# A change to a kernel

A Trainium2 kernel in raw Bass. Each change is traced through the code before it is run; then its result is given, and at the end why.

## The inputs

From the reference program:

~~~python
D_MODEL = 1024
BATCH = 1
SEQ = 512
DEPTH = 1
MOBA_HEADS = 8
MOBA_HEAD_DIM = 64
MOBA_BLOCK = 256
MOBA_TOPK = 3
MOBA_Q_CHUNK = 32
GLA_HEADS = 4
GLA_DK = D_MODEL // 2 // GLA_HEADS
GLA_DV = D_MODEL // GLA_HEADS
GLA_GATE_RANK = 16
GLA_GATE_TAU = 16.0
GLA_CHUNK = 64
T5_BUCKETS = 32
T5_MAX_DIST = 128
D_FF = 4 * D_MODEL
EPS = 1e-6
MOBA_WIDTH = MOBA_HEADS * MOBA_HEAD_DIM
GLA_K_WIDTH = GLA_HEADS * GLA_DK
GLA_V_WIDTH = GLA_HEADS * GLA_DV
IN_SPLIT_SIZES = (MOBA_WIDTH, MOBA_WIDTH, MOBA_WIDTH,
                  GLA_K_WIDTH, GLA_K_WIDTH, GLA_V_WIDTH, GLA_GATE_RANK, GLA_V_WIDTH,
                  D_MODEL, D_MODEL)
IN_SPLIT_POINTS = tuple(sum(IN_SPLIT_SIZES[:i + 1]) for i in range(len(IN_SPLIT_SIZES) - 1))
D_IN = sum(IN_SPLIT_SIZES)
DEPTH_2 = 2
FOX_HEADS = 8
FOX_HEAD_DIM = 64
FOX_WIDTH = FOX_HEADS * FOX_HEAD_DIM
RET_HEADS = 4
RET_HEAD_DIM = 128
RET_WIDTH = RET_HEADS * RET_HEAD_DIM
MIX_WIDTH = FOX_WIDTH + RET_WIDTH
D_FF_2 = 4 * D_MODEL
def setup_inputs(seed=0):
    out = dict(first_inputs(seed))
    for name, value in second_inputs(seed + 1).items():
        if name != "x":
            out[name + "_2"] = value
    return out
def setup_inputs(seed=0):
    import zlib
    import numpy as np
    out = dict(_drawn_inputs(seed))
    spreads = {}
    factors = {'moba_q_norm_g': 8.0,
     'moba_k_norm_g': 8.0,
     'gla_gate_bias': 3.581,
     'gla_out_norm_g': 3.25,
     'ret_gn_g_2': 8.0}
    for name, (base, spread) in spreads.items():
        noise = np.random.default_rng([zlib.crc32(name.encode()), seed]).standard_normal(out[name].shape)
        drawn = base * np.exp(spread * noise) if base else spread * noise
        out[name] = jnp.asarray(drawn.astype(out[name].dtype))
    for name, factor in factors.items():
        out[name] = (out[name] * factor).astype(out[name].dtype)
    return out
~~~

## The kernel

This version passes the check below. Parts that the changes do not touch are left out, as marked.

~~~python
from contextlib import ExitStack
import numpy as np
import concourse.bass as bass
from concourse import mybir
F32 = mybir.dt.float32
F32R = mybir.dt.float32r
BF16 = mybir.dt.bfloat16
U32 = mybir.dt.uint32
ALU = mybir.AluOpType
ACT = mybir.ActivationFunctionType
AX = mybir.AxisListType
KB = 1024
S = 512
NEG = -1.0e30
C_ID, C_BLK, C_GM, C_CM, C_COS, C_SIN, C_DEC, C_OH, C_END = 0, 128, 256, 384, 512, 1024, 1536, 3584, 4224
V_G1, V_G2, V_MQ, V_MK, V_GB, V_GO, V_LN1G, V_LN1B, V_LN2G, V_LN2B, V_RG, V_BF, V_T5, V_END = (
# ... lines 17 to 38 left out
def flat(ws):
    out = []
    for w in ws:
# ... lines 42 to 45 left out
        else:
            out.append(w)
# ... lines 48 to 51 left out
class Queue:
    def __init__(self, sem):
        self.sem, self.ops, self.seen = sem, [], {}
    def op(self, fn, *waits, sem=None, inc=1, signal=True):
        need = {}
        for s, v in flat(waits):
            if v > self.seen.get(s, 0):
                need[s] = max(need.get(s, 0), v)
        self.seen.update(need)
        s = (sem or self.sem) if signal else None
        if s:
            s.n += inc
        self.ops.append((list(need.items()), fn, s, inc))
        return (s, s.n) if s else None
    def run(self, eng):
        for need, fn, s, inc in self.ops:
# ... lines 68 to 70 left out
            if s:
                ins.then_inc(s.h, inc)
def build(nc, xT, w_in, gate_up, w_bm, w_bg, w_out, w_up, w_down, w_in2, w_out2, w_ff1, w_ff2,
          consts, params, out, vrev, cneg):
    ctx = ExitStack()
    with ctx:
        base = -(-nc.sbuf_base // 64) * 64
        def at(name, off_kb, shape, dt=F32):
            return nc.alloc_sbuf_tensor_at(name, shape, dt, offset=base + int(off_kb * KB))
        def sem(name):
# ... lines 81 to 86 stand in the diff
        wl = [at(f"wl{i}", 32 + 4 * i, [128, 1024], F32R) for i in range(4)]
        for i, off in enumerate((54, 62, 84)):
            wh.append(at(f"wxh{i}", 111 + off, [128, 1024], F32R))
            wl.append(at(f"wxl{i}", 115 + off, [128, 1024], F32R))
        Phi, Plo = at("Phi", 48, [128, 8, S], F32R), at("Plo", 64, [128, 8, S], F32R)
        Qhi, Qlo = at("Qhi", 80, [128, 8, S], F32R), at("Qlo", 96, [128, 8, S], F32R)
        g0 = 112
# ... lines 94 to 97 left out
        prm = at("prm", g0 + 2.5, [128, V_END])
# ... lines 99 to 103 left out
        tB = at("tB", g0 + 7, [128, S])
# ... lines 105 to 107 left out
        ident, blk = cst[:, 0:128], cst[:, 128:256]
        epsc = rcol[:, 8:9]
        eps5 = rcol[:, 9:10]
        rtok = rcol[:, 0:4]
        banks = [ctx.enter_context(nc.psum_tensor(f"ps{i}", [128, 512], F32)) for i in range(8)]
        free = [None] * 8
        def done(*queues):
            return [(q.sem, q.sem.n) for q in queues]
        slabs, pieces = [], []
        def slab(src, k0, k1, c0, c1, kind):
            v = src.rearrange("(k p) c -> p k c", p=128)[:, k0:k1, c0:c1]
            nk, ncol = k1 - k0, c1 - c0
            cuts = {"T": [(0, nk, j, min(j + 128, ncol)) for j in range(0, ncol, 128)],
                    "V": [(j, j + 2, 0, ncol) for j in range(0, nk, 2)],
                    "B": [(0, nk, j, j + 256) for j in range(0, ncol, 256)]}[kind]
            n = len(slabs)
            slabs.append([(v, nk, ncol, 0)])
            for j, c in enumerate(cuts):
                pieces.append((n, 0, c, j == len(cuts) - 1))
        def pair_cols(src, j):
            v = src.rearrange("(k p) c -> p k c", p=128)
            n = len(slabs)
            slabs.append([(v[:, :, c:c + 128], 8, 128, o) for o, c in ((0, 128 * j), (1024, 512 + 128 * j))])
            pieces.append((n, 0, (0, 8, 0, 128), False))
            pieces.append((n, 1, (0, 8, 0, 128), True))
        def cols(src, c0, c1, k0=0, k1=8):
            for c in range(c0, c1, 256):
                slab(src, k0, k1, c, min(c + 256, c1), "T")
        def values(src, c0, c1):
            for c in range(c0, c1, 512):
                for k in (0, 4):
                    slab(src, k, k + 4, c, c + 512, "V")
# ... lines 140 to 175 left out
        st_landed, st_free = {}, [None, None]
        w_tok, w_free, slot = {}, [None] * 7, {}
        state = {"slab": 0, "prep": 0, "use": 0, "bank": 0, "ahead": 3}
        ring_free = [0, 1, 2, 3]
        def load_slab():
            n = state["slab"]
# ... lines 182 to 190 stand in the diff
                ring_free.append(u)
            state["ahead"] = 6
        def narrow():
            ring_free[:] = [u for u in ring_free if u < 4]
            state["ahead"] = 3
        def release(i, t):
            w_free[slot[i]] = t
            if slot[i] < 4 or state["ahead"] > 3:
                ring_free.append(slot[i])
        def prepare():
            i = state["prep"]
            if i == len(pieces) or not ring_free:
                return
            state["prep"] += 1
            u = slot[i] = ring_free.pop(0)
            n, part, (k0, k1, c0, c1), last = pieces[i]
            _, nk, ncol, o = slabs[n][part]
            src = stage[n % 2][:, o:o + nk * ncol].rearrange("p (k c) -> p k c", k=nk)[:, k0:k1, c0:c1]
            size = (k1 - k0) * (c1 - c0)
            m = c1 - c0
            if m <= 16:
                both = wh[u][:, 0:8 * (32 + m)].rearrange("p (k c) -> p k c", k=8)
# ... lines 213 to 221 stand in the diff
            if last:
                st_free[n % 2] = [t_hi, t_lo]
                load_slab()
        def piece(ahead=None):
            i = state["use"]
            state["use"] += 1
            most = max(state["prep"] + 1 + (i + 1) % 2, i + 1)
            while state["prep"] < min(i + (ahead or state["ahead"]), len(pieces), most) and ring_free:
                prepare()
            return i, w_tok[i]
        class Act:
            def __init__(self, hi, lo):
                self.hi, self.lo, self.t, self.free = hi, lo, [None] * 8, None
        P, Q = Act(Phi, Plo), Act(Qhi, Qlo)
        def product(o, w, k, c, x, kx, first, last, *waits, tok=slice(0, S), t_x=None):
            hi, lo, t_hi, t_lo = w
            PE.op(lambda e: e.matmul(o, hi[:, k, c], x.hi[:, kx, tok], start=first, stop=False),
                  t_hi, t_x or x.t[kx], list(waits), signal=False)
            PE.op(lambda e: e.matmul(o, hi[:, k, c], x.lo[:, kx, tok], start=False, stop=False), signal=False)
            return PE.op(lambda e: e.matmul(o, lo[:, k, c], x.hi[:, kx, tok], start=False, stop=last),
                         t_lo, sem=s_wpe, signal=last)
        def next_bank():
            b = state["bank"] % 4
            state["bank"] += 1
            return b
        def gemm(x, nk, evac):
            i, w = piece()
            width = w[0].shape[2]
            for c0 in range(0, width, 128):
                m = min(128, width - c0)
                b = next_bank()
                o = banks[b][0:m, :]
                for k in range(nk):
                    t = product(o, w, k, slice(c0, c0 + m), x, k, k == 0, k == nk - 1, free[b] if k == 0 else None)
                    tick()
                free[b] = evac(o, t)
            x.free = t
            release(i, t)
        def gemm_thin(x, dst, wait):
            i, (w, _, t_hi, t_lo) = piece()
            n, b = w.shape[2], next_bank()
            m = n - 32
            for k in range(8):
                for v in (x.hi, x.lo):
                    last = k == 7 and v is x.lo
                    t = PE.op(lambda e, k=k, v=v, last=last: e.matmul(
                        banks[b][0:n, :], w[:, k, :], v[:, k, :], start=(k == 0 and v is x.hi), stop=last),
                        t_hi, t_lo, x.t[k], free[b] if k == 0 else None, sem=s_wpe, signal=last)
# ... lines 270 to 272 left out
            t = V.op(lambda e: e.tensor_copy(dst, banks[b][32:n, :]), t, wait)
            free[b] = V.op(lambda e: e.tensor_tensor(dst, dst, banks[b][0:m, :], ALU.add), t)
            return free[b]
        def gemm_pair(x, evac0, evac1, order=range(8), between=None):
            two = [(piece(), next_bank()) for _ in range(2)]
            for n, k in enumerate(order):
# ... lines 279 to 281 left out
                        release(i, t)
                        x.free = t
                        free[b] = t
                    tick()
            if between:
                between()
# ... lines 288 to 297 stand in the diff
                        o = banks[b][:, :]
                        PE.op(lambda e, k=k, kk=kk, sl=sl, o=o, hi=hi: e.matmul(o, x.hi[:, kk, sl], hi[:, k, :],
                                                                                start=(kk == 0), stop=False),
                              t_hi, x.t[kk], free[b] if kk == 0 else None, signal=False)
                        PE.op(lambda e, k=k, kk=kk, sl=sl, o=o, hi=hi: e.matmul(o, x.lo[:, kk, sl], hi[:, k, :],
                                                                                start=False, stop=False), signal=False)
                        t = PE.op(lambda e, k=k, kk=kk, sl=sl, o=o, lo=lo: e.matmul(o, x.hi[:, kk, sl], lo[:, k, :],
# ... lines 305 to 307 left out
                    if q == 3:
                        free[b] = evac(n, banks[b][:, :], t)
# ... lines 310 to 312 left out
        def step_background():
            while background:
# ... lines 315 to 320 left out
        def after_ticks(n, f):
            pending.append([n, f])
        def tick():
# ... lines 324 to 329 left out
            while pace[1] >= 1.0:
# ... lines 331 to 342 left out
        def finish_background():
            while background:
                step_background()
        def split(x, k, src, t_src, sc=None, after=None):
            hi, lo = x.hi[:, k, :], x.lo[:, k, :]
            if sc is None:
                t1 = A.op(lambda e: e.activation(hi, src, ACT.Copy), t_src, x.free, after)
                t2 = V.op(lambda e: e.tensor_tensor(lo, src, hi.bitcast(F32), ALU.subtract), t1, t_src, x.free, after)
            else:
                t1 = A.op(lambda e: e.activation(hi, src, ACT.Copy, scale=sc), t_src, x.free, after)
                t2 = V.op(lambda e: e.scalar_tensor_tensor(out=lo, in0=src, scalar=sc, in1=hi.bitcast(F32),
                                                           op0=ALU.mult, op1=ALU.subtract), t1, t_src, x.free, after)
            x.t[k] = [t1, t2]
            return [t1, t2]
        s_c = [sem(f"s_load{i}") for i in range(14)]
        xv = xT.rearrange("(k p) t -> p k t", p=128)
        def load_x(k):
# ... lines 360 to 367 stand in the diff
        c2 = V.op(lambda e: e.memset(onec[:, :], 1.0 / 1024))
        c3 = V.op(lambda e: e.memset(onev[:, :], 1.0 / 256))
        c4 = V.op(lambda e: e.memset(epsc, 1e-6))
        c5 = V.op(lambda e: e.memset(eps5, 1e-5))
        t_cst = A.op(lambda e: e.dma_start(cst[:, :], consts[:, 0:256]), sem=s_c[5], inc=16)
        cm2 = at("cm2", g0 + 73, [128, 256])
        t_cm2 = A.op(lambda e: e.dma_start(cm2[:, :], consts[:, 256:512]), sem=s_c[11], inc=16)
        oh = at("oh", g0 + 66, [33, 640])
        t_oh = A.op(lambda e: e.dma_start(oh[:, :], consts[0:33, C_OH:C_OH + 640]), sem=s_c[6], inc=16)
        gup = at("gup", g0 + 92, [16, 512])
# ... lines 378 to 390 stand in the diff
            else:
                t_acc = V.op(lambda e, k=k: e.tensor_tensor(accq[:, :], accq[:, :], sq[k % 2][:, :], ALU.add),
                             t_s, t_acc)
            sq_free[k % 2] = t_acc
        t_xread = [t_s, t_acc, P.t[7]]
        t_maskf = V.op(lambda e: e.tensor_copy(maskf[:, :], cm2[:, 128:256]), t_cm2)
        c8 = V.op(lambda e: e.tensor_copy(gmask[:, :], cm2[:, 0:128]), t_cm2)
        c9 = V.op(lambda e: e.tensor_scalar(mqs, prm[:, V_MQ:V_MQ + 1], 0.125, None, ALU.mult), t_prm)
        t_const = [c9, t_prm, t_cst]
        def rms_scale(t_acc, rb_use=None):
            t_m = PE.op(lambda e: e.matmul(banks[4][:, :], onec[:, :], accq[:, :], start=True, stop=True),
                        t_acc, free[4], t_const)
            t = A.op(lambda e: e.activation(tB[:, :], banks[4][:, :], ACT.Ln, bias=epsc), t_m, rb_free[0], t_const)
            free[4] = t
            t = A.op(lambda e: e.activation(rB[:, :], tB[:, :], ACT.Exp, scale=-0.5), t, rb_use)
            rb_free[0] = t
            t_rB[:] = [t]
        t_rB, t_rtok = [], []
        def first_scale():
# ... lines 410 to 413 left out
            t = A.op(lambda e: e.activation(rcol[:, 4:8], banks[5][:, 0:4], ACT.Ln, bias=epsc), t_m)
            free[5] = t
            t_rtok.append(A.op(lambda e: e.activation(rtok, rcol[:, 4:8], ACT.Exp, scale=-0.5), t))
        Eb = [at(f"E{i}", g0 + 10 + 2 * i, [128, S]) for i in range(2)]
        val = [at(f"val{i}", g0 + 14 + 2 * i, [128, S]) for i in range(2)]
        def pair_ring(name, off):
            return [[at(f"{name}{what}{i}", off + 2 * n + 6 * i, [128, S], F32R)
                     for n, what in enumerate(("qs", "kh", "kl"))] for i in range(2)]
        ring = [pair_ring(f"m{p}", g0 + 18 + 12 * p) for p in range(2)]
        vv = at("vv", g0 + 42, [128, 4, 8, 128], F32R)
        pS = [at(f"pS{i}", g0 + 58 + 2 * i, [128, S]) for i in range(4)]
        PT = [at(f"PT{i}", g0 + 66 + 6.5 * i, [128, 13, 128], F32R) for i in range(2)]
        ym = at("ym", g0 + 84, [128, 4, S])
        gqk = at("gqk", 80, [128, 8, S])
        gv = at("gv", 96, [128, 4, 1024])
# ... lines 429 to 437 stand in the diff
                                                         stop=True), t_l, t_oh, free[b])
                t.append(V.op(lambda e, b=b, c=c: e.tensor_copy(rev[:, c:c + 320], banks[b][:, 0:320]), t_m))
                free[b] = t[-1]
            many = bass.AP(tensor=rev[:, :].tensor, offset=0, ap=[[640, 128], [0, 8], [1, 640]])
            return G.op(lambda e: e.dma_start(vrev.rearrange("h (a b) c -> (h a) b c", b=8), many), t, sem=s_c[8], inc=16)
        s_E = [sem(f"s_E{i}") for i in range(2)]
        t_E, E_free = {}, {}
        def load_E(h, *waits):
            src = bass.AP(tensor=vrev.tensor, offset=vrev.offset + 127 + h * 128 * 640, ap=[[639, 128], [1, S]])
            t_E[h] = G.op(lambda e: e.dma_start(Eb[h % 2][:, :], src), list(waits), sem=s_E[h % 2], inc=16)
        def to_sb(dst, t_r):
            def f(o, t, dst=dst):
                return V.op(lambda e: e.tensor_tensor(dst, o, rB[0:o.shape[0], :], ALU.mult), t, t_r)
# ... lines 451 to 454 left out
        class Heads:
# ... lines 456 to 461 left out
            def room(self, j):
                if j < 2:
                    return None
                while j - 2 not in self.last_score:
                    step_background()
                return self.last_score[j - 2]
            def queries(self, j, src, t, sc, *waits):
                wait = [self.room(j), list(waits)]
                ts = []
                for h in (2 * j, 2 * j + 1):
                    qs, r, other = self.tiles(h)[0], hp(h), hp(h + 1)
                    hi, x = qs[r, :], src[r, :]
                    t1 = A.op(lambda e, hi=hi, x=x: e.activation(hi, x, ACT.Copy, scale=sc), t, wait)
                    t2 = V.op(lambda e, hi=hi, x=x, qs=qs, other=other: e.scalar_tensor_tensor(
                        out=qs[other, :], in0=x, scalar=sc, in1=hi.bitcast(F32), op0=ALU.mult, op1=ALU.subtract), t1, t)
                    self.t.setdefault(h, []).append([t1, t2])
                    ts += [t1, t2]
                return ts
            def keys(self, j, src, t, *waits):
                wait = [self.room(j), list(waits)]
                ts = []
                for h in (2 * j, 2 * j + 1):
                    _, kh, kl = self.tiles(h)
                    r, other, s = hp(h), hp(h + 1), s_dup[j % 2][h % 2]
                    hi, lo, x = kh[r, :], kl[r, :], src[r, :]
                    t1 = A.op(lambda e, hi=hi, x=x: e.activation(hi, x, ACT.Copy), t, wait)
                    t2 = V.op(lambda e, hi=hi, lo=lo, x=x: e.tensor_tensor(lo, x, hi.bitcast(F32), ALU.subtract), t1, t)
                    G.op(lambda e, hi=hi, kh=kh, other=other: e.dma_start(kh[other, :], hi), t1, wait, sem=s, inc=16)
                    t3 = G.op(lambda e, lo=lo, kl=kl, other=other: e.dma_start(kl[other, :], lo), t2, wait, sem=s, inc=16)
                    self.t.setdefault(h, []).append([t1, t2, t3])
# ... lines 492 to 494 left out
        owed = []
        def settle():
            while owed:
                owed.pop(0)()
        def qk_square(heads, m, t_in):
            v, s = val[m % 2], sq[m % 2]
# ... lines 501 to 516 stand in the diff
            t = V.op(lambda e: e.scalar_tensor_tensor(out=v[:, :], in0=v[:, :], scalar=gain, in1=s[:, :],
                                                      op0=ALU.mult, op1=ALU.mult), t)
            sq_free[m % 2] = t
            if m % 2:
                val_free[1] = heads.keys(j, v, t, t_xread)
            else:
                val_free[0] = heads.queries(j, v, t, 1.0, t_xread)
        def softmax_heads(heads, vv, t_v, bias_of, finished):
# ... lines 525 to 529 left out
            def scores(n):
# ... lines 531 to 534 left out
                bias, t_b = biases[n]
                qs, kh, kl = heads.tiles(h)
                q = qs[:, 128 * i:128 * i + 128]
                PE.op(lambda e: e.matmul(banks[sb][:, 0:w], q, kh[:, 0:w], start=True, stop=False),
                      heads.t[h], free[sb], signal=False)
                t = PE.op(lambda e: e.matmul(banks[sb][:, 0:w], q, kl[:, 0:w], start=False, stop=True))
                if n % 8 == 7:
                    heads.last_score[n // 8] = t
                t = V.op(lambda e: e.tensor_tensor_reduce(p[:, 0:w], banks[sb][:, 0:w], bias, -1.0, 3.0e38,
# ... lines 544 to 546 left out
            def exponentials(n):
# ... lines 548 to 550 left out
                t_exp[n] = A.op(lambda e: e.activation(p[:, 0:w], p[:, 0:w], ACT.Exp, bias=nm[:, c:c + 1], scale=-1.0,
# ... lines 552 to 555 left out
            def normalise(n):
                if 0 <= n < 32:
                    w, p = 128 * (n % 4 + 1), pS[n % len(pS)]
                    t_norm[n] = A.op(lambda e: e.activation(p[:, 0:w], p[:, 0:w], ACT.Copy, scale=ri[:, n:n + 1]), t_ri[n])
            def turn(n):
# ... lines 561 to 567 left out
                hi, lo = (x[:, i:4 * i + 1:3, :] for x in (hi_T, lo_T))
                src = banks[6][:, 0:w].rearrange("p (j q) -> p j q", j=i + 1)
# ... lines 570 to 573 left out
            def weigh(h):
# ... lines 575 to 581 left out
                PT_free[0] = free[7] = t
                def end():
                    free[7] = finished(h, o, t)
                owed.append(end)
            bias_for(0)
            bias_for(1)
            for n in range(-3, 32):
                while not heads.ready((n + 3) // 4):
                    yield
                normalise(n + 1)
                settle()
# ... lines 593 to 595 left out
                settle()
# ... lines 597 to 603 left out
            settle()
# ... lines 605 to 607 left out
            settle()
        def split_values(vv, b, o, t, sc, *waits):
            o8 = o.rearrange("p (h d) -> p h d", h=8)
            hi, lo = vv[:, b, :, 0:64], vv[:, b, :, 64:128]
            t1 = A.op(lambda e: e.activation(hi, o8, ACT.Copy, scale=sc), t, list(waits))
            t2 = V.op(lambda e: e.scalar_tensor_tensor(out=lo, in0=o8, scalar=sc, in1=hi.bitcast(F32),
                                                       op0=ALU.mult, op1=ALU.subtract), t1, t)
            return [t1, t2]
        def both_halves(dst, o, t, *waits):
            t1 = A.op(lambda e: e.activation(dst, o[64:128, :], ACT.Copy), t, list(waits))
            return V.op(lambda e: e.tensor_tensor(dst, o[0:64, :], dst, ALU.add), t1, t)
        pS_free, PT_free = [None] * 4, [None]
# ... lines 620 to 622 left out
        moba = Heads(ring)
        def ev_val(m):
            def ev(o, t):
                t1 = V.op(lambda e: e.tensor_tensor(val[m % 2][:, :], o, rB[:, :], ALU.mult),
                          t, t_rB, t_xread, val_free[m % 2])
                after_ticks(2, lambda: qk_square(moba, m, t1))
# ... lines 629 to 638 stand in the diff
        gemm_tok(P, ev_mv)
        ym_t = [None] * 4
        def moba_done(h, o, t):
            ym_t[h // 2] = both_halves(ym[hp(h), h // 2, :], o, t)
            return ym_t[h // 2]
        def moba_bias(h, i):
            if i == 1 and 1 <= h < 7:
                load_E(h + 1, bias_done[4 * h - 1])
            return Eb[h % 2][:, 128 * (3 - i):S], t_E[h]
        background.append(softmax_heads(moba, vv, t_mv, moba_bias, moba_done))
# ... lines 649 to 652 left out
        def ev_gqk(j):
            def ev(o, t):
                t_gqk[j] = to_sb(gqk[:, j, :], t_rB)(o, t)
                return t_gqk[j]
            return ev
        for ev in (ev_val(2), ev_val(3), ev_gqk(0), ev_gqk(1), ev_val(4), ev_val(5), ev_gqk(2), ev_gqk(3),
                   ev_gqk(4), ev_val(6), ev_val(7), ev_gqk(5), ev_gqk(6), ev_gqk(7)):
            gemm(P, 8, ev)
        t_gv = []
        for half in range(2):
            def ev_gv(b, o, t, half=half):
                t_gv.append(V.op(lambda e: e.tensor_scalar(gv[:, b, 512 * half:512 * half + 512], o, rtok[:, b:b + 1],
                                                           None, ALU.mult), t, t_rtok))
# ... lines 666 to 669 left out
        t_glow.append(V.op(lambda e: e.tensor_tensor(glow[:, :], glow[:, :], rB[0:16, :], ALU.mult), t, t_rB))
        t_moba = [ym_t, PT_free, pS_free, free[4:8]]
# ... lines 672 to 684 left out
        tg1 = V.op(lambda e: e.memset(AT[:, :, :], 0.0), t_moba, t_rB, t_rtok)
        t_on = [None] * 4
        def log_sigmoid(z, bias, n, t, w_a, w_b, dst_a, dst_b):
# ... lines 688 to 693 left out
        def gla():
            last = [tg0, tg1]
            for hd in range(4):
# ... lines 697 to 699 left out
                bias = prm[:, V_GB + hd:V_GB + hd + 1]
# ... lines 701 to 737 left out
                for n in range(7):
# ... lines 739 to 745 left out
                    else:
                        t_s = V.op(lambda e, n=n, b=b: e.scalar_tensor_tensor(
# ... lines 748 to 753 left out
                for vh in range(2):
# ... lines 755 to 769 left out
                    t_l = t
# ... lines 771 to 795 left out
        for j in range(8):
            def ev(o, t, j=j):
# ... lines 798 to 800 left out
        for j in range(8):
            def ev(o, t, j=j):
# ... lines 803 to 820 left out
        background.append(spaced([lambda j=j: gate_output(j) for j in range(8)], 3))
        background.append(spaced([lambda j=j: sigmoid_of(gm, j, t_gm) for j in range(8)], 3))
        pace[0] = 1.0
        for j in range(8):
            def ev(o, t, j=j):
# ... lines 826 to 829 left out
        background.append(spaced([lambda j=j: sigmoid_of(gh, j, t_gg) for j in range(8)], 1))
        background.append(spaced([lambda j=j: split(P, j, go[:, j, :], t_go[j]) for j in range(8)], 2))
        xr = at("xr", g0 + 60, [128, 8, S])
        t_x = SP.op(lambda e: e.dma_start(xr[:, :, :], xv),
                    done(PE, V, A), sem=s_c[10], inc=16)
# ... lines 835 to 843 left out
        for j in range(8):
            def ev(o, t, j=j):
# ... lines 846 to 849 left out
            gemm(P, 8, ev)
            split(Q, j, gh[:, j, :], t_gg[j])
        t_h = [None] * 8
        t_acc = None
        for j in range(8):
            def ev(o, t, j=j):
                t_h[j] = V.op(lambda e: e.tensor_tensor(H[:, j, :], o, xr[:, j, :], ALU.add), t, t_x, Q.t[j])
                return t_h[j]
            gemm(Q, 8, ev)
            split(P, j, H[:, j, :], t_h[j], prm[:, V_G2 + j:V_G2 + j + 1])
            s = sq[j % 2]
            t_s = A.op(lambda e, j=j, s=s: e.activation(s[:, :], H[:, j, :], ACT.Square), t_h[j], sq_free[j % 2])
            if j == 0:
                t_acc = V.op(lambda e: e.tensor_copy(accq[:, :], sq[0][:, :]), t_s, done(PE))
            else:
                t_acc = V.op(lambda e, s=s: e.tensor_tensor(accq[:, :], accq[:, :], s[:, :], ALU.add), t_s, t_acc)
            sq_free[j % 2] = t_acc
        rl = [at("rl0", g0 + 28, [128, S]), at("rl1", g0 + 30, [128, S])]
        fq2 = [at("f0", g0 + 32, [128, S]), at("f1", g0 + 34, [128, S])]
        def hidden(scale_tok=None):
            t_start = done(PE, V, A)
            rl_free, f_free = [t_start, t_start], [t_start, t_start]
            def up(j, o, t):
# ... lines 873 to 881 left out
                f_free[j % 2] = split(Q, j, f[:, :], t)
                return t_r
            return up
        def ff(up, first, begun, whole):
            for g in range(4):
                for j in range(begun if g == 0 else 0, 8):
                    gemm(P, 8, lambda o, t, j=j: up(j, o, t))
                for j in range(whole if g == 3 else 8):
                    def ev(o, t, j=j, g=g):
                        if first and g == 0:
                            t_h[j] = V.op(lambda e: e.scalar_tensor_tensor(
                                out=H[:, j, :], in0=H[:, j, :], scalar=first, in1=o, op0=ALU.mult, op1=ALU.add),
                                t, t_h[j])
                        else:
                            t_h[j] = V.op(lambda e: e.tensor_tensor(H[:, j, :], H[:, j, :], o, ALU.add), t, t_h[j])
                        return t_h[j]
                    if g == 3 and j == 0 and whole == 6:
                        narrow()
                    gemm(Q, 8, ev)
                    if g == 3:
                        yield j
        up1 = hidden(t_rB)
        widen(done(PE, V, A))
        gemm_pair(P, lambda o, t: up1(0, o, t), lambda o, t: up1(1, o, t), between=lambda: rms_scale(t_acc, done(V)))
        for j in ff(up1, None, 2, 6):
            split(P, j, H[:, j, :], t_h[j])
        for j in (6, 7):
            def ev(o, t, j=j):
                t_h[j] = V.op(lambda e: e.tensor_tensor(H[:, j, :], H[:, j, :], o, ALU.add), t, t_h[j])
                return t_h[j]
            gemm(Q, 8, ev)
# ... lines 913 to 920 left out
        class Norm:
# ... lines 922 to 925 left out
            def tile(self, j):
# ... lines 927 to 931 left out
                if j == 1:
                    background.append(spaced([self.centre], 3))
# ... lines 934 to 936 left out
            def centre(self):
                t = PE.op(lambda e: e.matmul(banks[4][:, :], onec[:, :], accq[:, :], start=True, stop=True),
                          self.acc, free[4])
                self.t_c = free[4] = A.op(lambda e: e.activation(cB[:, :], banks[4][:, :], ACT.Copy, scale=4.0),
                                          t, self.start)
                self.acc = [self.acc, t]
            def deviate(self, k, sl):
# ... lines 944 to 950 left out
                t = A.op(lambda e: e.activation(s[:, sl], d8[:, k, sl], ACT.Square), t, sq_free[k % 2])
# ... lines 952 to 965 left out
        class Half:
# ... lines 967 to 981 left out
            def scale(self):
# ... lines 983 to 987 left out
                t = A.op(lambda e: e.activation(tB[:, sl], qB[:, sl], ACT.Ln, bias=eps5), t, rb_free[0])
                self.r = A.op(lambda e: e.activation(rB[:, sl], tB[:, sl], ACT.Exp, scale=-0.5), t, n.start)
            def times(self, *ks):
                sl = self.sl
                for k in ks:
                    t = V.op(lambda e, k=k: e.tensor_tensor(d8[:, k, sl], d8[:, k, sl], rB[:, sl], ALU.mult),
                             self.r, self.y[k])
                    g, b = (prm[:, v + k:v + k + 1] for v in (self.vg, self.vb))
                    self.fin[k] = A.op(lambda e, k=k, g=g, b=b: e.activation(H[:, k, sl], d8[:, k, sl], ACT.Identity,
                                                                             bias=b, scale=g), t)
                    if self.keep:
                        self.sub[k] = A.op(lambda e, k=k: e.activation(P.hi[:, k, sl], H[:, k, sl], ACT.Copy),
                                           self.fin[k], P.free)
            def lows(self, *ks):
                sl = self.sl
                for k in ks if self.keep else ():
                    t = V.op(lambda e, k=k: e.tensor_tensor(P.lo[:, k, sl], H[:, k, sl], P.hi[:, k, sl].bitcast(F32),
                                                            ALU.subtract), self.sub[k])
                    self.sub[k] = [self.sub[k], t]
        def last_three(norm, scale, vg, vb, nxt, out_half=None, last_wide=False):
            tail = [piece(1) for _ in range(3)]
            low = [next_bank() for _ in range(3)]
            high = [next_bank(), 6, 7]
            A_, B_ = (Half(norm, sl, vg, vb, nxt is not None) for sl in halves)
            def part(p, hf, ks, then=True):
                sl, (i, w), b = halves[hf], tail[p], (low, high)[hf][p]
                for k in ks:
                    t = product(banks[b][:, sl], w, k, slice(0, 128), Q, k, k == 0, k == 7, free[b], tok=sl)
                if ks[-1] != 7:
                    return
                j = 5 + p
                if scale:
                    t1 = V.op(lambda e: e.scalar_tensor_tensor(out=H[:, j, sl], in0=H[:, j, sl], scalar=scale,
                                                               in1=banks[b][:, sl], op0=ALU.mult, op1=ALU.add),
                              t, t_h[j])
                else:
                    t1 = V.op(lambda e: e.tensor_tensor(H[:, j, sl], H[:, j, sl], banks[b][:, sl], ALU.add),
                              t, t_h[j])
                t_h[j] = [t_h[j], t1]
                free[b] = t1
                if hf:
                    Q.free = t
                    release(i, t)
                norm.late(j, sl)
            part(0, 0, range(8))
            part(1, 0, range(8))
            while nxt and state["prep"] < state["use"] + 3:
                prepare()
            if last_wide:
# ... lines 1037 to 1049 stand in the diff
            for k in range(2, 5):
                A_.times(k)
                A_.lows(k - 1)
            part(2, 1, range(8))
            norm.add()
            if nxt:
                two = [(piece(1), next_bank()) for _ in range(3)]
            def head(half, ks):
                for k in ks if nxt else ():
                    for (i, w), b in two:
                        t = product(banks[b][:, half.sl], w, k, slice(0, 128), P, k, k == 0, k == 7, free[b],
                                    tok=half.sl, t_x=half.sub[k])
                        if k == 7 and half is B_:
# ... lines 1063 to 1081 stand in the diff
            B_.times(0)
            for k in range(1, 8):
                B_.times(k)
                B_.lows(k - 1)
                if nxt is None:
# ... lines 1087 to 1093 stand in the diff
                P.t[k] = [A_.sub.get(k), B_.sub.get(k)]
            rb_free[0] = B_.r
            sq_free[:] = [norm.acc2, norm.acc2]
            if nxt:
                t = head(B_, range(8))
                for (_, b), ev in zip(two, nxt):
                    free[b] = ev(banks[b][:, :], t)
        fring = [pair_ring("f0", g0 + 54), pair_ring("f1", g0 + 28)]
        fvv = at("x_fvv", g0 + 66, [128, 4, 8, 128], F32R)
        pS = [at(f"x_pS{i}", g0 + 12 + 2 * i, [128, S]) for i in range(2)] + [rB, tB]
# ... lines 1104 to 1121 left out
        parked = bass.AP(tensor=vrev.tensor, offset=vrev.offset, ap=[[S, 128], [128 * S, 8], [1, S]])
        def decay(h):
            return dec[:, h - 1, :] if h else accq[:, :]
        for L in range(2):
# ... lines 1126 to 1133 left out
            if L == 0:
                gemm_pair(P, ev_fq(0), ev_fk(0))
                gemm(P, 8, ev_fq(1))
# ... lines 1137 to 1139 left out
            gemm(P, 8, ev_fk(1))
            t_park = SP.op(lambda e: e.dma_start(parked, H[:, :, :]), t_h, sem=s_l[4], inc=16)
            t_tab = SP.op(lambda e: e.dma_start(tab[:, :, :], consts[:, C_COS:C_COS + 1024].rearrange(
                "p (a t) -> p a t", a=2)), Q.free, sem=s_l[0], inc=16)
            t_dec0 = SP.op(lambda e: e.dma_start(accq[:, :], consts[:, C_DEC:C_DEC + S]), done(PE, V), sem=s_l[3], inc=16)
# ... lines 1145 to 1153 left out
            t_cn = G.op(lambda e, L=L: e.dma_start(cneg[L], lsb), t1, sem=s_l[1], inc=16)
# ... lines 1155 to 1169 left out
            def load_cb(h, L=L):
                src = cneg[L][h:h + 1, :]
                t_Cb[h] = G.op(lambda e: e.dma_start(Cb[h % 2][:, :], bass.AP(
                    tensor=src.tensor, offset=src.offset, ap=[[0, 128], [1, S]])),
                    t_cn, cb_read[h - 2] if h >= 2 else t_park, sem=s_cb[h % 2], inc=16)
# ... lines 1175 to 1206 left out
            def ev_r(j):
                def ev(o, t):
# ... lines 1209 to 1234 left out
            t_back = SP.op(lambda e: e.dma_start(H[:, :, :], parked), t_fox, r_free, sem=s_l[4], inc=16)
            t_h[:] = [t_back] * 8
            t_dec = [t_dec0] + 3 * [SP.op(lambda e: e.dma_start(dec[:, :, :], consts[:, C_DEC + S:C_DEC + 4 * S].rearrange(
                "p (a t) -> p a t", a=3)), t_fox, sem=s_l[2], inc=16)]
# ... lines 1239 to 1249 left out
            def retention():
                it_free, norm = t_fox, iter(())
                for h in range(4):
# ... lines 1253 to 1274 left out
                    t_o = A.op(lambda e, h=h: e.activation(yr[:, h, :], banks[6][:, :], ACT.Copy), t, t_fox)
# ... lines 1276 to 1281 left out
            background.append(retention())
            pace[0] = 0.62
            t_rg, gated = [None] * 4, []
            def gate():
                for j in range(4):
                    if j not in gated and t_y[j] and t_rg[j]:
                        gated.append(j)
                        t_y[j] = V.op(lambda e, j=j: e.tensor_tensor(yr[:, j, :], yr[:, j, :], rg[:, j, :], ALU.mult),
                                      t_y[j], t_rg[j])
            for j in range(4):
                def ev(o, t, j=j):
                    t_rg[j] = A.op(lambda e: e.activation(rg[:, j, :], o, ACT.Copy), t, t_fox)
                    return t_rg[j]
                gemm(P, 8, ev)
# ... lines 1296 to 1301 left out
            t_s = [V.op(lambda e, j=j: e.tensor_tensor(sg[:, j, :], sg[:, j, :], yr[:, j, :], ALU.mult), t_s[j], t_y[j])
                   for j in range(4)]
            for j in range(4):
                split(Q, 4 + j, sg[:, j, :], t_s[j], after=t_ret)
            A.op(lambda e: e.preload_act_table_set("natural_log_exp_and_others"), signal=False)
            def ev_out(j):
                def ev(o, t):
                    t_h[j] = V.op(lambda e: e.scalar_tensor_tensor(out=H[:, j, :], in0=H[:, j, :], scalar=alpha, in1=o,
                                                                   op0=ALU.mult, op1=ALU.add), t, t_h[j])
                    return t_h[j]
                return ev
            widen(done(PE, V, A))
            gemm_pair(Q, ev_out(0), ev_out(1))
            sq_free[:] = [done(PE, V), done(PE, V)]
            norm = Norm()
            norm.tile(0)
            norm.tile(1)
            for j in range(2, 5):
                gemm(Q, 8, ev_out(j))
                norm.tile(j)
            up = hidden()
            last_three(norm, alpha, V_LN1G + 8 * L, V_LN1B + 8 * L,
                       [lambda o, t, j=j: up(j, o, t) for j in range(3)])
            norm = None
            for j in ff(up, alpha, 3, 5):
                if norm is None:
                    sq_free[:] = [done(PE, V), done(PE, V)]
# ... lines 1329 to 1332 left out
        def out_half(hf, fin, k=None):
            ks = (0, 4) if k is None else (k - 1,) if k % 2 else ()
            n = 4 if k is None else 2
            for k0 in ks:
                SP.op(lambda e, k0=k0: e.dma_start(ov[:, k0:k0 + n, halves[hf]], H[:, k0:k0 + n, halves[hf]]),
                      [fin[j] for j in range(k0, k0 + n)], sem=s_out, inc=16)
        last_three(norm, None, V_LN2G + 8, V_LN2B + 8, None, out_half)
        assert state["use"] == len(pieces)
        block = ctx.enter_context(nc.Block())
        @block.sync
        def _(e):
            SP.run(e)
# ... lines 1345 to 1357 left out
def kernel(**inputs):
# ... lines 1359 to 1365 left out
    prm = _np.zeros((128, V_END), _np.float32)
    prm[:, V_G1:V_G1 + 8] = column(a["norm1_g"][0])
    prm[:, V_G2:V_G2 + 8] = column(a["norm2_g"][0])
    for at, name in ((V_MQ, "moba_q_norm_g"), (V_MK, "moba_k_norm_g")):
        prm[0:64, at] = a[name][0]
        prm[64:128, at] = a[name][0]
    prm[:, V_GB:V_GB + 4] = column(a["gla_gate_bias"][0])
    prm[:, V_GO:V_GO + 2] = column(a["gla_out_norm_g"][0])
    for at, name in ((V_LN1G, "ln1_g_2"), (V_LN1B, "ln1_b_2"), (V_LN2G, "ln2_g_2"), (V_LN2B, "ln2_b_2")):
# ... lines 1375 to 1390 left out
    vrev = nc.dram_tensor("vrev", (8, 128, 640), _mybir.dt.float32, kind="Internal").ap()
    cneg = nc.dram_tensor("cneg", (2, 8, 512), _mybir.dt.float32, kind="Internal").ap()
# ... lines 1393 to 1397 left out
~~~

## The check

Each version is built for the chip and then run in the instruction-level simulator with its race detector on. The run must end, and the outputs must be finite and agree with the reference within bounds. A version can fail by a data race, a semaphore race, a deadlock, NaN or inf, wrong values, a read of memory that it has not written, or a refusal by the build. The simulator fills memory that was never written with NaN and refuses most reads of bytes that still belong to an earlier tile.

## Change 1, to the kernel above

~~~diff
--- before.py
+++ after.py
@@ -81,6 +81,7 @@
             return Sem(ctx.enter_context(nc.semaphore(name)))
         PE, V, A, G, SP = (Queue(sem(n)) for n in ("s_pe", "s_dve", "s_act", "s_pool", "s_sp"))
         s_st = [sem(f"s_stage{i}") for i in range(2)]
+        s_first = sem("s_first")
         s_whi, s_wlo, s_wpe = sem("s_whi"), sem("s_wlo"), sem("s_wpe")
         stage = [at(f"stage{i}", 8 * i, [128, 2048]) for i in range(2)]
         wh = [at(f"wh{i}", 16 + 4 * i, [128, 1024], F32R) for i in range(4)]
@@ -182,9 +183,12 @@
             if n == len(slabs):
                 return
             state["slab"] += 1
-            for v, nk, ncol, o in slabs[n]:
+            for part, (v, nk, ncol, o) in enumerate(slabs[n]):
+                if n == 0 and part:
+                    t_x.append(load_x(0))
                 dst = stage[n % 2][:, o:o + nk * ncol].rearrange("p (k c) -> p k c", k=nk)
-                st_landed[n] = SP.op(lambda e, dst=dst, v=v: e.dma_start(dst, v), st_free[n % 2], sem=s_st[n % 2], inc=16)
+                st_landed[n, part] = SP.op(lambda e, dst=dst, v=v: e.dma_start(dst, v), st_free[n % 2],
+                                           sem=s_first if n == 0 and part else s_st[n % 2], inc=16)
         def widen(t):
             for u in (4, 5, 6):
                 w_free[u] = t
@@ -213,9 +217,9 @@
                 hi, lo = both[:, :, 0:m], both[:, :, 32:32 + m]
             else:
                 hi, lo = (w[u][:, 0:size].rearrange("p (k c) -> p k c", k=k1 - k0) for w in (wh, wl))
-            t_hi = A.op(lambda e: e.activation(hi, src, ACT.Copy), st_landed[n], w_free[u], sem=s_whi)
+            t_hi = A.op(lambda e: e.activation(hi, src, ACT.Copy), st_landed[n, part], w_free[u], sem=s_whi)
             t_lo = V.op(lambda e: e.tensor_tensor(lo, src, hi.bitcast(F32), ALU.subtract),
-                          st_landed[n], t_hi, w_free[u], sem=s_wlo)
+                          st_landed[n, part], t_hi, w_free[u], sem=s_wlo)
             if m <= 16:
                 t_lo = [t_lo, V.op(lambda e: e.memset(both[:, :, m:32].bitcast(F32), 0.0), w_free[u], sem=s_wlo)]
             w_tok[i] = (both if m <= 16 else hi, lo, t_hi, t_lo)
@@ -288,10 +292,11 @@
             for ((i, w), b), evac in zip(two, (evac0, evac1)):
                 free[b] = evac(banks[b][:, :], free[b])
         def gemm_tok(x, evac):
+            first = state["bank"]
             for q in range(4):
                 i, (hi, lo, t_hi, t_lo) = piece()
                 for n in range(4):
-                    b = (state["bank"] + n) % 4
+                    b = (first + n) % 4
                     for k in range(2):
                         kk = 2 * q + k
                         sl = slice(128 * n, 128 * n + 128)
@@ -360,8 +365,8 @@
             return SP.op(lambda e: e.dma_start(H[:, 2 * k:2 * k + 2, :], xv[:, 2 * k:2 * k + 2, :]),
                          sem=s_c[k], inc=16)
         t_prm = A.op(lambda e: e.dma_start(prm[:, :], params), sem=s_c[4], inc=16)
+        t_x = []
         load_slab()
-        t_x = [load_x(0)]
         t_x += [load_x(k) for k in (1, 2, 3)]
         load_slab()
         c1 = V.op(lambda e: e.memset(ones[:, :], 1.0))
@@ -378,13 +383,17 @@
         t_gup = A.op(lambda e: e.dma_start(gup[:, :], gate_up), sem=s_c[7], inc=16)
         A.op(lambda e: e.preload_act_table_set("natural_log_exp_and_others"), signal=False)
         prepare()
-        prepare()
         mqs = rcol[:, 10:11]
         sq = [at("sq0", g0 + 80, [128, S]), at("sq1", g0 + 82, [128, S])]
         sq_free, rb_free = [None, None], [None]
+        lhs = at("t5col", g0 + 72, [33, 128])
+        t5 = bass.AP(tensor=prm[:, :].tensor, offset=V_T5, ap=[[V_END, 33], [1, 8], [0, 16]])
+        t_l = V.op(lambda e: e.tensor_copy(lhs[:, :].rearrange("p (h c) -> p h c", h=8), t5), t_prm)
         t_acc = None
         for k in range(8):
             split(P, k, H[:, k, :], [t_x[k // 2], t_prm], prm[:, V_G1 + k:V_G1 + k + 1])
+            if k == 0:
+                prepare()
             t_s = A.op(lambda e, k=k: e.activation(sq[k % 2][:, :], H[:, k, :], ACT.Square), t_x[k // 2], sq_free[k % 2])
             if k == 0:
                 t_acc = V.op(lambda e: e.tensor_copy(accq[:, :], sq[0][:, :]), t_s, done(PE))
@@ -429,9 +438,6 @@
         nm, sm, ri = stat[:, 0:32], stat[:, 32:64], stat[:, 64:96]
         def t5_bias():
             rev = at("rev", g0 + 69, [128, 640])
-            lhs = at("t5col", g0 + 72, [33, 128])
-            t5 = bass.AP(tensor=prm[:, :].tensor, offset=V_T5, ap=[[V_END, 33], [1, 8], [0, 16]])
-            t_l = V.op(lambda e: e.tensor_copy(lhs[:, :].rearrange("p (h c) -> p h c", h=8), t5), t_prm)
             t = []
             for b, c in ((6, 0), (7, 320)):
                 t_m = PE.op(lambda e, b=b, c=c: e.matmul(banks[b][:, 0:320], lhs[:, :], oh[:, c:c + 320], start=True,
@@ -501,16 +507,16 @@
             t = A.op(lambda e: e.activation(s[:, :], v[:, :], ACT.Square), t_in, sq_free[m % 2])
             after_ticks(7, lambda: qk_mean(heads, m, t))
         def qk_mean(heads, m, t):
-            settle()
             s = sq[m % 2]
-            t = PE.op(lambda e: e.matmul(banks[7][:, :], blk, s[:, :], start=True, stop=True), t, free[7], t_const)
-            sq_free[m % 2] = free[7] = t
-            owed.append(lambda: qk_scale(heads, m, t))
+            b = 7 if m < 2 else next_bank()
+            t = PE.op(lambda e: e.matmul(banks[b][:, :], blk, s[:, :], start=True, stop=True), t, free[b], t_const)
+            sq_free[m % 2] = free[b] = t
+            owed.append(lambda: qk_scale(heads, m, t, b))
             after_ticks(2, settle)
-        def qk_scale(heads, m, t):
+        def qk_scale(heads, m, t, b):
             j, v, s = m // 2, val[m % 2], sq[m % 2]
-            t = A.op(lambda e: e.activation(tB[:, :], banks[7][:, :], ACT.Ln, bias=epsc), t, rb_free[0])
-            free[7] = t
+            t = A.op(lambda e: e.activation(tB[:, :], banks[b][:, :], ACT.Ln, bias=epsc), t, rb_free[0])
+            free[b] = t
             t = A.op(lambda e: e.activation(s[:, :], tB[:, :], ACT.Exp, scale=-0.5), t)
             rb_free[0] = t
             gain = prm[:, V_MK:V_MK + 1] if m % 2 else mqs
@@ -629,10 +635,12 @@
                 return t1
             return ev
         gemm_pair(P, ev_val(0), ev_val(1), between=first_scale)
-        t_vrev = t5_bias()
-        PT_free[0] = [t_vrev, c8, t_maskf]
-        load_E(0, t_vrev, t_xread, t_rB, t_rtok)
-        load_E(1)
+        def first_biases():
+            t_vrev = t5_bias()
+            PT_free[0] = [t_vrev, c8, t_maskf]
+            load_E(0, t_vrev, t_xread, t_rB, t_rtok)
+            load_E(1)
+        after_ticks(4, first_biases)
         def ev_mv(b, o, t):
             t_mv[b] = split_values(vv, b, o, t, rtok[:, b:b + 1], t_rtok)
             return t_mv[b]
@@ -1037,13 +1045,13 @@
                 narrow()
             part(2, 0, range(8))
             norm.add()
-            part(0, 1, range(3))
+            part(0, 1, range(5))
             A_.mean()
             A_.minus(0, 1, 2, 3)
-            part(0, 1, (3, 4))
+            part(0, 1, (5, 6))
             A_.scale()
             A_.minus(4, 5, 6, 7)
-            part(0, 1, (5, 6, 7))
+            part(0, 1, (7,))
             A_.times(0, 1)
             A_.lows(0)
             part(1, 1, range(8))
@@ -1063,19 +1071,21 @@
                             P.free = t
                             release(i, t)
                 return t if nxt else None
-            head(A_, (0, 1))
+            head(A_, (0, 1, 2))
             B_.mean()
             A_.times(5)
             A_.lows(4)
             B_.minus(0, 1)
-            head(A_, (2, 3))
+            head(A_, (3, 4))
             B_.scale()
             A_.times(6)
             A_.lows(5)
             B_.minus(2, 3, 4)
             A_.times(7)
             A_.lows(6, 7)
-            head(A_, (4, 5, 6, 7))
+            if nxt:
+                prepare()
+            head(A_, (5, 6, 7))
             if not nxt:
                 out_half(0, A_.fin)
             B_.minus(5, 6, 7)
@@ -1087,7 +1097,6 @@
                     out_half(1, B_.fin, k)
             B_.lows(7)
             if nxt:
-                prepare()
                 prepare()
             for k in range(8):
                 t_h[k] = [A_.fin[k], B_.fin[k]]
~~~

### Trace

1. Hunks in order.
- `s_first`: one new semaphore.
- `load_slab`: tokens become `st_landed[n, part]`. For slab 0, `load_x(0)` is issued between the two parts, and part 1 uses `s_first`.
- `prepare`: both operations wait on the part's own token.
- `gemm_tok`: the start bank is captured in `first`.
- Start: `t_x` begins empty, and one `prepare()` moves behind `split(P, 0, ...)`.
- T5: `lhs` at g0+72 and its copy move ahead of the splits.
- `qk_mean`/`qk_scale`: the leading `settle()` goes. The bank is 7 for m < 2, else `next_bank()`.
- `first_biases` is delayed by 4 ticks inside the token gemm.
- `last_three`: k ranges and one `prepare()` shift.

2. Slab 0. Pieces 0 and 1 feed `gemm_pair(P, ev_val(0), ev_val(1))`, which are columns 0..127 and 512..639, the shape `pair_cols` makes. Part 0 raises `s_st[0]` to 16. Then `t_x.append(load_x(0))` runs, and part 1 raises `s_first` to 16. `t_x` ends with four entries, so `t_x[k // 2]` is good for k = 0..7. `t_x = []` precedes `load_slab()`, and the append happens only for n == 0, so the later rebinding of `t_x` is harmless. Slab 2 waits for piece 1's `t_hi` and `t_lo`, which follow piece 0's on their queues, so `stage0` is not overwritten early.

3. A pair slab with n > 0: is the part-0 token sound? With the semaphore at X before it, part 0's token is X+16 and part 1's is X+32, both on `s_st[n % 2]` and both in flight together. The Trainium skill, on why a DMA increments by 16, says that two DMAs in flight on one semaphore can meet the lower wait before the first has landed. The old code gave both pieces the last token, X+32. Whether such slabs exist depends on the calls in lines 140 to 175, which are left out. The `src, j` parameters and the consecutive `ev_val(2), ev_val(3)` make them likely. This remains a possible semaphore race, unproved from the printed lines.

4. Early `lhs`. It occupies g0+72 to g0+72.5. `oh` ends at g0+68.5, `rev` at g0+71.5, and `cm2` starts at g0+73. `PT[0]` covers g0+66 to g0+72.5 but is used only after `PT_free[0]`, which holds `t_vrev`. The copy waits `t_prm`. `t_l` is still the token that the T5 matmuls wait on, now as a name of the outer scope. Nothing printed collides.

5. Delayed `first_biases`. It is registered after the pair gemm and fires on tick 4 of the token gemm. Its matmuls go to banks 6 and 7, outside the four gemm banks, and each leaves `free[b]` as the copy's token. `load_E(0, ...)` and `load_E(1)` remain adjacent on the Pool queue, so the second is issued behind the first one's waits. The softmax generator is appended after `gemm_tok`. The exact tick calls there are in omitted lines, but sixteen (q, n) groups leave ample room for four ticks.

6. Bank 7 for m = 0 and m = 1. `gemm_pair` calls both evacuators at its end, back to back:
`for ((i, w), b), evac in zip(two, (evac0, evac1)):`
Each runs `after_ticks(2, lambda: qk_square(moba, m, t1))`. Both squares fall due together at tick 2, and each registers its mean 7 ticks later. `qk_mean` for 0 and for 1 therefore both come due at tick 9. Had the omitted body of `tick` run only one entry per tick, they would come at neighbouring ticks, still ahead of a settle due 2 ticks after the first mean.

7. Emission by hand.
- m = 0: `b = 7`. The PE queue gets the matmul into bank 7 with `start=True`, call its token T0. Then `free[7] = T0` and `qk_scale(0)` goes into `owed`.
- m = 1: `b = 7` again. Another `start=True` matmul into the same bank waits for its square, for `free[7]`, which is T0, and for the constants. T0 is the PE's own first matmul, not a read of its result. Call the new token T1; `qk_scale(1)` is owed.
- Two ticks later `settle` emits `activation(tB[:, :], banks[7][:, :], ACT.Ln, bias=epsc)` for m = 0, waiting on T0 and `rb_free[0]` only, then the same for m = 1 on T1.

8. Does anything put the first Ln before the second matmul? The removed line did. `settle()` at the head of `qk_mean` emitted `qk_scale(0)` and set `free[7]` to the Ln's token before matmul 1 was queued. With it gone, no PE wait names that Ln; it is not even emitted when matmul 1 is. The other `settle` calls sit in the softmax generator, appended only after `gemm_tok`. `first_biases` ran at tick 4 and touches neither.

9. Could the Ln at least be ordered after matmul 1? Its `t` is T0, and `rb_free[0]` is a ScalarE token. The token gemm's evacuations, whose ScalarE waits name later PE work, start only at `q == 3`, past ticks 9 to 11 on any count of one or two ticks per group. So the ScalarE read and the PE write of bank 7 are unordered. The Trainium skill's PSUM page calls such simultaneous access by two engines to one bank and quadrant a collision, with wrong data read. Even when the read comes late, head pair 0's queries take the keys' mean square.

10. m ≥ 2. `next_bank()` takes the bank after the running gemm's, waiting on its `free[b]`. Then `free[b]` is briefly only the matmul's token, but `settle` comes 2 ticks later while a gemm lasts 8, and the bank recurs only after four draws. Means for successive m are a gemm apart. `first` in `gemm_tok` keeps its banks fixed. The trouble is confined to the first pair.

11. `last_three`. `part(0, 1, ...)` covers 0..4, 5..6, 7, and only the last call passes the `ks[-1] != 7` return. `head(A_, (0, 1, 2))` uses `sub` entries after `lows` up to 3. (3, 4) follows `lows(4)`, and (5, 6, 7) follows `lows(6, 7)`. The early `prepare()` takes a slot from `ring_free` guarded by `w_free[u]`, and an empty ring returns at once.

12. Weighing. The bank 7 read of `qk_scale(0)` against the matmul of `qk_mean(1)` is unordered, arises early in the first token gemm, and follows from printed lines. The shared staging semaphore comes later and rests on omitted calls. Wrong values could be the consequence if the detector were silent. The forecast is a data race on PSUM bank 7.

Verdict before the run: it fails with a data race (chance of passing: 4 in 100).

### Result

The version failed with a data race.

~~~text
PsumBankConflict: PSUM bank conflict (core 0): PE WRITE(ps7) and the earlier Activation READ(ps7) both use PSUM bank 7, partitions 0-31, and nothing orders them: the earlier instruction is Activation instruction #34 and engine PE is only synchronized with Activation instructions through #32.
Prior Instruction I-1239 : ACT Activation wait:S[s_pe]>=8 out=[dt.float32@tB_79_set:[[512, 128], [1, 512]]] in=[dt.float32@ps7_set:[[512, 128], [1, 512]], dt.float32@rcol_77_set+8:[[16, 128], [1, 1]], 1, 0] func=ActivationFunctionType.Ln  update:S[s_act]++1
Current Instruction I-7986 :  PE Matmult wait:S[s_pe]>=8 out=[dt.float32@ps7_set:[[512, 128], [1, 512]]] in=[dt.float32@sq1_86_set:[[512, 128], [1, 512]], dt.float32@cst_69_set+128:[[256, 128], [1, 128]]] start_tensor_calc=True stop_tensor_calc=True tile_size=(128, 128) tile_position=(0, 0)  update:S[s_pe]++1
~~~

## Trying a fix

Steps 7 and 8: the Ln I-1239 (Activation #34) and the matmul I-7986 both wait `s_pe` >= 8; PE knows Activation only through #32. Settling before mean 1 puts the Ln in `free[7]`. Step 3's unordered staging increments, likely reached, need the last part's token for n > 0.

~~~diff
--- before.py
+++ after.py
@@ -190,4 +190,6 @@
                 st_landed[n, part] = SP.op(lambda e, dst=dst, v=v: e.dma_start(dst, v), st_free[n % 2],
                                            sem=s_first if n == 0 and part else s_st[n % 2], inc=16)
+            if n:
+                st_landed[n, 0] = st_landed[n, part]
         def widen(t):
             for u in (4, 5, 6):
@@ -509,4 +511,6 @@
         def qk_mean(heads, m, t):
             s = sq[m % 2]
+            if m == 1:
+                settle()
             b = 7 if m < 2 else next_bank()
             t = PE.op(lambda e: e.matmul(banks[b][:, :], blk, s[:, :], start=True, stop=True), t, free[b], t_const)
~~~

`settle` now emits `qk_scale(0)` before mean 1 takes bank 7, so its matmul waits for the Ln. Later means keep their drawn banks. Later pair slabs wait for both increments, as in the passing kernel, while slab 0 keeps `s_first`. Both edits restore earlier orderings and add no storage. What remains is a second fault in the moved T5 work, the drawn banks or `last_three`, partly resting on omitted lines. Chance of passing: 85 in 100.

The patched version passed the check.

The run confirms that the patched version passes; it was not run on a chip. The `settle()` at m = 1 cures the bank 7 fault, and mean 1's matmul again waits for the Ln of mean 0; a separate free bank for mean 1 would be another cure, which was not tried. The staging edit was not tested alone, and "likely reached" is a guess at left-out slab calls, so its need is unproven.

## Why change 1 failed

The deciding rule, in the message and in the Trainium skill on PSUM, is that two engines must not use one bank and quadrant unordered. Before the change, the unconditional `settle()` at the head of `qk_mean` protected the shared bank. On a chip, overlap raises `PSUM_COLLISION` and a colliding read mostly returns wrong data. A late Ln would take the keys' mean square.

The trace in hindsight. The forecast was right, by the right cause. Steps 6 to 8 decided it.

One side claim is false. Step 10: "Means for successive m are a gemm apart". In the printed order `ev_val(3)` and `ev_val(4)` are three gemms apart, and `ev_val(5)` and `ev_val(6)` four. One gemm is the minimum, so its conclusion stands.

Steps 5, 6 and 9 leaned on the left-out body of `tick` and calls in `gemm_tok`, so step 12's "follows from printed lines" claims too much. The result confirms the unordered pair.

Step 3's doubt, the part-0 token on a shared `s_st`, rests on left-out slab calls and is not settled by either run. The patched version does not have it: for n > 0 part 0 takes the last part's token. A wait for the lower count would race with the other part's increment, which is ordered neither after that wait nor after the increments that it counts.

To carry over. When a flush such as `settle()` is removed from a function that defers the reader of a PSUM bank, check for every reuse of that bank that the next write waits for the reader, through `free[b]` or another wait, and not only for the earlier writer.
